# A change to a kernel

A Trainium2 kernel in Tile. Each change is traced through the code before it is run; then its result is given, and at the end why.

## The inputs

From the reference program:

~~~python
D_MODEL = 1024
BATCH = 1
SEQ = 512
DEPTH = 2
GRID_W = 64
CTX_LEN = 256
D_CONV = 512
CONV_K = 31
D_SSD = 512
SSD_HEADDIM = 64
SSD_HEADS = D_SSD // SSD_HEADDIM
SSD_GROUPS = 2
SSD_STATE = 128
SSD_CONV_K = 5
SSD_CHUNK = 128
D_BC = SSD_GROUPS * SSD_STATE
D_XBC = D_SSD + 2 * D_BC
D_MIX = D_CONV + D_SSD
D_IN = 2 * D_CONV + D_SSD + D_XBC + 2 * SSD_HEADS
MOE_GROUPS = 4
MOE_PER_GROUP = 4
N_EXPERTS = MOE_GROUPS * MOE_PER_GROUP
MOE_TOPK = 2
EXPERT_FF = 256
RMS_EPS = 1e-6
LN_EPS = 1e-5
kernel_name = "hymba_conformer_ssd_hmoe_prefix_dit"
_drawn_inputs = setup_inputs
def setup_inputs(seed: int = 0) -> dict:
    key = jax.random.key(seed)
    ks = iter(jax.random.split(key, 40))
    f32 = jnp.float32
    def nrm(shape, scale):
        return scale * jax.random.normal(next(ks), shape, f32)
    def gain(shape):
        return 1.0 + nrm(shape, 0.02)
    dt0 = jnp.exp(jax.random.uniform(next(ks), (DEPTH, 2, SSD_HEADS), f32,
                                     math.log(1e-3), math.log(1e-1)))
    return {
        "x": nrm((BATCH, SEQ, D_MODEL), 1.0),
        "c": nrm((BATCH, D_MODEL), 1.0),
        "ctx": nrm((BATCH, CTX_LEN, D_MODEL), 1.0),
        "c_ctx": nrm((D_MODEL,), 1.0),
        "w_ada": nrm((DEPTH, D_MODEL, 6 * D_MODEL), 0.5 * D_MODEL ** -0.5),
        "b_ada": nrm((DEPTH, 6 * D_MODEL), 0.02),
        "g_mix": gain((DEPTH, D_MODEL)),
        "g_ffn": gain((DEPTH, D_MODEL)),
        "w_in": nrm((DEPTH, D_MODEL, D_IN), D_MODEL ** -0.5),
        "conv_w": nrm((DEPTH, CONV_K, D_CONV), CONV_K ** -0.5),
        "conv_b": nrm((DEPTH, D_CONV), 0.02),
        "conv_ln_g": gain((DEPTH, D_CONV)),
        "conv_ln_b": nrm((DEPTH, D_CONV), 0.02),
        "ssd_conv_w": nrm((DEPTH, SSD_CONV_K, D_XBC), SSD_CONV_K ** -0.5),
        "ssd_conv_b": nrm((DEPTH, D_XBC), 0.02),
        "dt_bias": dt0 + jnp.log(-jnp.expm1(-dt0)),
        "a_log": jnp.log(jax.random.uniform(next(ks), (DEPTH, 2, SSD_HEADS), f32, 1.0, 16.0)),
        "d_skip": gain((DEPTH, SSD_HEADS)),
        "ssd_norm_g": gain((DEPTH, D_SSD)),
        "w_out": nrm((DEPTH, D_MIX, D_MODEL), D_MIX ** -0.5),
        "w_router_group": nrm((DEPTH, D_MODEL, MOE_GROUPS), D_MODEL ** -0.5),
        "b_router_group": nrm((DEPTH, MOE_GROUPS), 0.01),
        "w_router_expert": nrm((DEPTH, D_MODEL, N_EXPERTS), D_MODEL ** -0.5),
        "b_router_expert": nrm((DEPTH, N_EXPERTS), 0.01),
        "w_gate": nrm((DEPTH, N_EXPERTS, D_MODEL, EXPERT_FF), D_MODEL ** -0.5),
        "w_up": nrm((DEPTH, N_EXPERTS, D_MODEL, EXPERT_FF), D_MODEL ** -0.5),
        "w_down": nrm((DEPTH, N_EXPERTS, EXPERT_FF, D_MODEL), EXPERT_FF ** -0.5),
        "g_final": gain((D_MODEL,)),
    }
def setup_inputs(seed=0):
    import zlib
    import numpy as np
    out = dict(_drawn_inputs(seed))
    spreads = {}
    factors = {'ctx': 3.786,
     'c_ctx': 3.158,
     'g_mix': 3.989,
     'g_ffn': 3.431,
     'conv_b': 4.487,
     'conv_ln_g': 7.657,
     'conv_ln_b': 6.524,
     'ssd_conv_b': 4.738,
     'd_skip': 64.0,
     'ssd_norm_g': 6.37,
     'b_router_group': 8.0,
     'b_router_expert': 8.0,
     'g_final': 9.855}
    for name, (base, spread) in spreads.items():
        noise = np.random.default_rng([zlib.crc32(name.encode()), seed]).standard_normal(out[name].shape)
        drawn = base * np.exp(spread * noise) if base else spread * noise
        out[name] = jnp.asarray(drawn.astype(out[name].dtype))
    for name, factor in factors.items():
        out[name] = (out[name] * factor).astype(out[name].dtype)
    return out
~~~

## The kernel

This version passes the check below. Parts that the changes do not touch are left out, as marked.

~~~python
from contextlib import ExitStack, contextmanager
import concourse.bass as bass
import concourse.tile as tile
from concourse import mybir
from concourse.bass import ds
from concourse._compat import with_exitstack
F32 = mybir.dt.float32
F32R = mybir.dt.float32r
BF = mybir.dt.bfloat16
I32 = mybir.dt.int32
AF = mybir.ActivationFunctionType
OP = mybir.AluOpType
AX = mybir.AxisListType
PSUM = bass.MemoryType.PSUM
DRAM = bass.MemoryType.DRAM
P = 128
D = 1024
NL, NX = 512, 256
NT = NL + NX
K8 = 8
NE = 16
NH = 8
RMS_EPS = 1e-6
LN_EPS = 1e-5
NS = 3
CAPS = (([128] * NS, [208, 176, 160, 160, 144, 128, 112, 96, 96, 80, 80, 64, 48]),
        ([96] * NS, [160, 128, 112, 112, 96, 80, 80, 72, 72, 48, 48, 40, 40]))
ON_POOL = (2,)
MAXOV = (12, 11)
def bcast(src, offset, ap):
    return bass.AP(tensor=src.tensor, offset=src.offset + offset, ap=ap)
def places(caps):
# ... lines 33 to 35 left out
    for p in range(nd):
        seq.append((p, False, dyn[p]))
        k = -(-len(single) // (nd - p))
        seq += [(q, False, dyn[q]) for q in single[:k]]
# ... lines 40 to 42 left out
    for p, static, n in seq:
        out.append((p, static, b, 0, row, n))
        b += -(-n // P)
        row += n
# ... lines 47 to 51 left out
def hybrid_kernel(ctx: ExitStack, tc: tile.TileContext, x, c, ctxt, c_ctx, w_ada, b_ada, g_mix, g_ffn,
# ... lines 53 to 57 left out
    V, G, S, T = nc.vector, nc.gpsimd, nc.scalar, nc.tensor
    const = ctx.enter_context(tc.tile_pool(name="const", bufs=1))
    main = ctx.enter_context(tc.tile_pool(name="main", bufs=1))
    sml = ctx.enter_context(tc.tile_pool(name="sml", bufs=2))
    psum = ctx.enter_context(tc.tile_pool(name="psum", bufs=2, space=PSUM))
    dram = ctx.enter_context(tc.tile_pool(name="dram", bufs=1, space=DRAM))
    @contextmanager
    def behind(*inss):
        with ExitStack() as st:
            for ins in inss:
                st.enter_context(tc.issue_after(ins.ins))
            yield
    def mm_tile():
        return psum.tile([P, 1024], F32, name="mm")
    def tp_tile():
        return psum.tile([P, 512], F32, name="tp")
    def sm_tile():
        return psum.tile([P, 512], F32, name="sm")
    def chunk(src, i):
        return src[i * P:(i + 1) * P, :].rearrange("p (s f) -> p s f", s=2)
    def halves(t):
        return t.rearrange("p (s f) -> p s f", s=2)
    def load_x():
        t = main.tile([P, 2, 6, 512], F32, name="bigA")
        for src, c0, c1 in ((x, 0, 4), (ctxt, 4, 6)):
            for h in range(2):
                nc.sync.dma_start(out=t[:, h, c0:c1, :],
                                  in_=src[0].rearrange("(c p) (s f) -> s p c f", p=P, s=2)[h])
        return t
    start_stack = ExitStack()
    startp = start_stack.enter_context(tc.tile_pool(name="startp", bufs=1))
    crow = startp.tile([16, P], F32, name="crow")
    nc.sync.dma_start(out=crow[0:8, :], in_=c[0].rearrange("(k p) -> k p", p=P))
    nc.sync.dma_start(out=crow[8:16, :], in_=c_ctx.rearrange("(k p) -> k p", p=P))
    X = load_x()
    ones = const.tile([P, P], F32, name="ones")
    V.memset(ones, 1.0)
    inv512 = const.tile([P, P], F32, name="inv512")
    V.memset(inv512, 1.0 / 512.0)
    def tri(name, pat, cm, op, dt=F32):
        t = const.tile([P, P], dt, name=name)
        G.affine_select(out=t, in_=ones, pattern=[[pat, P]], compare_op=op, fill=0.0, base=0,
                        channel_multiplier=cm)
        return t
    ident = tri("ident", 1, -1, OP.is_equal)
    LE = tri("LE", 1, -1, OP.is_ge)
    GE = tri("GE", -1, 1, OP.is_ge)
    GT = tri("GT", -1, 1, OP.is_gt)
    LT = tri("LT", 1, -1, OP.is_gt)
    LEm, GEm = [const.tile([P, P], F32, name=n) for n in ("LEm", "GEm")]
    for dst, src in ((LEm, LE), (GEm, GE)):
        V.tensor_scalar(dst, src, src[:, 63:64], None, op0=OP.subtract)
    LTb = const.tile([P, P], BF, name="LTb")
    V.tensor_copy(LTb, LT)
    onesb = const.tile([P, P], BF, name="onesb")
    V.memset(onesb, 1.0)
    sel8 = const.tile([P, 4, 2], F32, name="sel8")
# ... lines 115 to 117 left out
    selsum = const.tile([P, 20], F32, name="selsum")
    tmp4 = startp.tile([P, 4, 20], F32, name="tmp4")
# ... lines 120 to 123 left out
    iota128 = const.tile([P, P], F32, name="iota128")
    G.iota(iota128, pattern=[[1, P]], base=0, channel_multiplier=0, allow_small_or_imprecise_dtypes=True)
    tokid = const.tile([P, 2, 6], F32, name="tokid")
    G.iota(tokid[:, 0], pattern=[[0, 6]], base=0, channel_multiplier=1, allow_small_or_imprecise_dtypes=True)
    G.iota(tokid[:, 1], pattern=[[1, 6]], base=0, channel_multiplier=0, allow_small_or_imprecise_dtypes=True)
    zrow = const.tile([P, 8], F32, name="zrow")
    V.memset(zrow, 0.0)
    w4 = const.tile([P, 4], F32, name="w4")
    for j in range(4):
        G.memset(w4[:, j:j + 1], float(8 >> j))
    exp0 = const.tile([P, 1], F32, name="exp0")
    S.activation(exp0, zrow[:, 0:1], AF.Exp)
    lg = const.tile([P, 6, 20], F32, name="lg")
    mhalf = const.tile([P, 8], F32, name="mhalf")
    V.memset(mhalf, -0.5)
    def columns(rows, n, name, pool=const):
        ps = sm_tile()
        T.transpose(ps[:, :n], rows, ident[:n, :n])
        t = pool.tile([P, n], F32, name=name)
        V.tensor_copy(t, ps[:, :n])
        return t
    ccol = columns(crow, 16, "ccol", startp)
    csil = startp.tile([P, 16], F32, name="csil")
    S.activation(csil, ccol, AF.Silu)
    cstat = const.tile([P, K8, 16, 2], F32, name="cstat")
    V.tensor_copy(cstat, csil.rearrange("p (s k) -> p k s", s=2)[:, :, None, :].to_broadcast([P, K8, 16, 2]))
    start_stack.close()
    dtb = const.tile([P, 2, 16], F32, name="dtb")
    alog = const.tile([P, 2, 16], F32, name="alog")
    dsk = const.tile([P, 2, 8], F32, name="dsk")
    rb = const.tile([P, 2, 2, 20], F32, name="rb")
    wr = const.tile([P, 2, K8, 32], F32, name="wr")
    pcol = const.tile([P, 120], F32, name="pcol")
    cwcol = [const.tile([P, 124], F32, name=f"cwcol{l}") for l in range(2)]
    av = const.tile([P, 2, 16], F32, name="av")
    half = const.tile([P, 2], F32, name="half")
# ... lines 160 to 162 left out
    block0, capv, rowsh = [const.tile([P, 2, 16], F32, name=n) for n in ("block0", "capv", "rowsh")]
# ... lines 164 to 169 left out
    def params():
        prow = main.tile([120, P], F32, name="t4", bufs=8)
# ... lines 172 to 174 left out
        cwrow = main.tile([124, 2, P], F32, name="t4", bufs=8)
# ... lines 176 to 196 left out
    def ada_steps(l, t):
        bt = main.tile([P, 512], F32, name="ad", bufs=3)
        nc.sync.dma_start(out=bt, in_=bcast(b_ada, l * 6144 + t * 2048, [[512, 4], [0, 32], [1, 512]]))
        gm = None
        if t != 1:
            gm = main.tile([P, 512], F32, name="ad", bufs=3)
            lo = 64 if t == 0 else 0
            V.memset(gm[64 - lo:128 - lo, :], 1.0)
            src = g_mix if t == 0 else g_ffn
            nc.sync.dma_start(out=gm[lo:lo + 64, :], in_=bcast(src, l * D, [[512, 2], [0, 32], [1, 512]]))
            V.tensor_scalar(bt[lo:lo + 64, :], bt[lo:lo + 64, :], 1.0, None, op0=OP.add)
        ps = sm_tile()
        for k in range(K8):
            w = main.tile([P, 2048], F32, name="wraw", bufs=3)
            nc.sync.dma_start(out=w, in_=w_ada[l, k * P:(k + 1) * P, t * 2048:(t + 1) * 2048])
            for j in range(4):
                T.matmul(ps[32 * j:32 * j + 32, :], cstat[:, k].rearrange("p r s -> p (r s)"),
                         w[:, j * 512:(j + 1) * 512], start=(k == 0), stop=(k == K8 - 1))
            if k < K8 - 1:
                yield
        sb = bt
        V.tensor_add(sb, ps, bt)
        if gm is not None:
            V.tensor_mul(sb, sb, gm)
        if t < 2:
            ps = sm_tile()
            for cc in range(4):
                T.matmul(ps[:, cc * 8:cc * 8 + 8], sb[:, cc * P:(cc + 1) * P],
                         sel8.rearrange("p j s -> p (j s)"), start=True, stop=True)
            at = const.tile([P, 4, 4, 2], F32, name="adaT")
            V.tensor_copy(at.rearrange("p c j s -> p (c j s)"), ps[:, 0:32])
        if t == 0:
            adaT[l] = at
        if t == 1:
            for s in range(2):
                for k in range(K8):
                    T.matmul(ps[:, 32 + 20 * s:52 + 20 * s], at[:, k % 4, 2 + k // 4, s:s + 1].to_broadcast([P, P]),
                             wr[:, l, k, 0:20], start=(k == 0), stop=(k == K8 - 1))
            V.tensor_add(rb[:, l], rb[:, l], ps[:, 32:72].rearrange("p (s e) -> p s e", s=2))
        if t > 0:
            ad = dram.tile([P, 512], F32, name=f"ada{l}{t}")
            nc.scalar.dma_start(out=ad, in_=sb)
            adad[l, t] = ad
        yield
    queue = []
    def ada_fill(n):
        while n and queue:
            if next(queue[0], "end") == "end":
                queue.pop(0)
            else:
                n -= 1
    def shift1(l, k, s):
        return adaT[l][:, k % 4, k // 4, s:s + 1]
    def gain1(l, k, s):
        return adaT[l][:, k % 4, 2 + k // 4, s:s + 1]
    def row_bcast(l, *which, tile=None):
        r = main.tile([P, 2, 2, 512], F32, name="wraw", bufs=3) if tile is None else tile
        for i, (t, jj, s) in enumerate(which):
            nc.sync.dma_start(out=r[:, i], in_=bcast(adad[l, t], (64 * jj + s) * 512,
                                                     [[0, P], [32 * 512, 2], [1, 512]]))
        return [r[:, i] for i in range(len(which))]
    def rstd_of(ss, n, width, eps):
        ms = sml.tile([P, 8], F32, name="ms")
        V.tensor_scalar(ms[:, :n], ss[:, :n], 1.0 / width, eps, op0=OP.mult, op1=OP.add)
        r = sml.tile([P, 8], F32, name="rstd")
        G.tensor_tensor(r[:, :n], ms[:, :n], mhalf[:, :n], op=OP.pow)
        return r
    streams = ((0, 4, 0, NL, 0), (4, 6, NL, NT, 1))
    def sumsq(src, ss, i):
        junk = main.tile([P, D], F32, name="t4", bufs=8)
        S.activation(halves(junk), src, AF.Square, accum_out=ss[:, i:i + 1])
    def big(q, dt=F32R):
        ts = (main.tile([P, K8, NL], dt, name=f"HL{q}"), main.tile([P, K8, NX], dt, name=f"HC{q}"))
        return lambda k, a, b: ts[0][:, k, a:b] if a < NL else ts[1][:, k, a - NL:b - NL]
    def modulate(src, n, hi, lo, scale, bias, mode):
        t = main.tile([P, 512], F32, name="ad", bufs=3)
        if mode == 0:
            V.tensor_scalar(t[:, :n], src, scale, bias, op0=OP.mult, op1=OP.add)
        else:
            S.activation(t[:, :n], src, AF.Identity, scale=scale, bias=bias)
        S.copy(hi, t[:, :n])
        (G if mode == 2 else V).tensor_sub(lo, t[:, :n], hi)
    def xcol(X, i, k):
        return X[:, k // 4, i, (k % 4) * P:(k % 4 + 1) * P]
    def norm_in(X, begin):
        ss = sml.tile([P, 8], F32, name="ss")
        for c0, c1, t0, t1, s in streams:
            for i in range(c0, c1):
                sumsq(X[:, :, i, :], ss, i)
            r = rstd_of(ss[:, c0:c1], c1 - c0, D, RMS_EPS)
            for i in range(c0, c1):
                V.tensor_scalar(X[:, :, i, :], X[:, :, i, :], r[:, i - c0:i - c0 + 1], None, op0=OP.mult)
        st = ExitStack()
        raw = st.enter_context(tc.tile_pool(name="rawp", bufs=1)).tile([P, K8, NT], F32, name="raw")
        for c0, c1, t0, t1, s in streams:
            for k in range(K8):
                ps = tp_tile()
                for i in range(c0, c1):
                    T.transpose(ps[:, (i - c0) * P:(i - c0 + 1) * P], xcol(X, i, k), ident)
                (S.copy if k % 2 else V.tensor_copy)(raw[:, k, t0:t1], ps[:, :t1 - t0])
        for _ in ada_steps(0, 0):
            pass
        begin()
        params()
        hh, hl = big(0), big(1)
        for k in range(K8):
            for d0, d1, s in ((0, NL, 0), (NL, NT, 1)):
                modulate(raw[:, k, d0:d1], d1 - d0, hh(k, d0, d1), hl(k, d0, d1),
                         gain1(0, k, s), shift1(0, k, s), 2 if s else 0)
        st.close()
        return hh, hl
    def norm_pair(h, i0, ready):
        dg = []
        for i in (i0, i0 + 1):
            junk = ready(i)
            ss = sml.tile([P, 8], F32, name="ss")
            S.activation(halves(junk), X[:, :, i, :], AF.Square, accum_out=ss[:, 0:1])
            r = rstd_of(ss, 1, D, RMS_EPS)
            d = main.tile([P, P], F32, name="diag", bufs=2)
            V.tensor_scalar(d, ident, r[:, 0:1], None, op0=OP.mult)
            dg.append(d)
        d0, d1, s = i0 * P, (i0 + 2) * P, i0 // 4
        for k in range(0, K8, 2):
            if i0 == 0:
                if k % 4 == 0:
                    pm = mm_tile()
                ps = pm[:, k % 4 * 256:k % 4 * 256 + 512]
            else:
                ps = (sm_tile if i0 == 2 and k >= 4 else tp_tile)()
            for j in range(4):
                T.matmul(ps[:, j * P:(j + 1) * P], xcol(X, i0 + j % 2, k + j // 2), dg[j % 2], start=True, stop=True)
            t = main.tile([P, 512], F32, name="ad", bufs=3)
            V.tensor_scalar(t[:, 0:256], ps[:, 0:256], gain1(1, k, s), shift1(1, k, s), op0=OP.mult, op1=OP.add)
            S.activation(t[:, 256:512], ps[:, 256:512], AF.Identity, scale=gain1(1, k + 1, s), bias=shift1(1, k + 1, s))
            t, ks = t.rearrange("p (k t) -> p k t", k=2), slice(k, k + 2)
            S.copy(h[0](ks, d0, d1), t)
            (G if s else V).tensor_sub(h[1](ks, d0, d1), t, h[0](ks, d0, d1))
    def load_w(src, c0, n, extra=None):
# ... lines 335 to 337 left out
        for k0 in range(0, K8, kper):
            t = main.tile([P, kper, w], F32, name="wp", bufs=2)
            r = src[k0 * P:(k0 + kper) * P]
            nc.sync.dma_start(out=t[:, :, :n], in_=r[:, c0:c0 + n].rearrange("(k p) n -> p k n", p=P))
            if extra is not None:
                nc.sync.dma_start(out=t[:, :, n:w],
                                  in_=r[:, extra:extra + 16].rearrange("(k p) n -> p k n", p=P))
            ts.append(t)
        return ts
    def split_w(raw, eng):
        parts = []
        kper = K8 // len(raw)
        for t in raw:
            hi = main.tile([P, kper, t.shape[2]], F32R, name="t4", bufs=8)
            lo = main.tile([P, kper, t.shape[2]], F32R, name="t4", bufs=8)
            S.copy(hi, t)
            eng.tensor_sub(lo, t, hi)
            parts.append((hi, lo))
        return [(lambda k, a, b, q=q: parts[k // kper][q][:, k % kper, a:b]) for q in range(2)]
    def weights(reqs, eng, first=()):
        raw = [load_w(*reqs[0])]
        nxt = None
        for i in range(len(reqs)):
            cur = nxt if nxt is not None else split_w(raw.pop(0), (*first, eng)[0])
            nxt = None
            if i + 1 < len(reqs):
                raw.append(load_w(*reqs[i + 1]))
                nxt = split_w(raw.pop(0), (*first[i + 1:], eng)[0])
            yield cur
    def mm3(dst, k, lh, ll, rh, rl):
        T.matmul(dst, lh, rh, start=(k == 0), stop=False)
        T.matmul(dst, lh, rl, start=False, stop=False)
        T.matmul(dst, ll, rh, start=False, stop=(k == K8 - 1))
    cts = (4, 5, 0, 1, 2, 3, 6, 7)
    def in_weights(l):
        wi = w_in[l]
        reqs = []
        for i in range(4):
            reqs += [(wi, 512 + P * i, P), (wi, P * i, P)]
        reqs += [(wi, 1024, 256, 2560)]
        reqs += [(wi, 1536 + P * ct, P) for ct in cts]
        reqs += [(wi, 1280, 256)]
        return weights(reqs, G, (V, V, V, V) if l else ())
    slotc = const.tile([P, 2, 6], I32, name="slotc")
    for l in range(2):
        last = l == 1
        stream = nxt_stream if last else in_weights(0)
        first = []
        if l == 0:
            hh, hl = norm_in(X, lambda: first.append(next(stream)))
            queue.extend(ada_steps(*lt) for lt in ((0, 1), (0, 2), (1, 0)))
        else:
            first.append(nxt_first)
            hh, hl = h1 = big(0), big(1)
            def ready(i):
                if i < 4:
                    pick_kept(i)
                    nc.sync.dma_start(out=chunk(xsave, i), in_=X[:, :, i, :])
                    return bufs[i % 2][0]
                return main.tile([P, D], F32, name="t4", bufs=8)
            norm_pair(h1, 0, ready)
            norm_pair(h1, 2, ready)
            for i in (4, 5):
                fetch(i)
                combine(i)
                pick_kept(i)
            moe_stack.close()
            queue.extend(ada_steps(*lt) for lt in ((1, 1), (1, 2)))
        mix_stack = ExitStack()
        mixp = mix_stack.enter_context(tc.tile_pool(name=f"mix{l}", bufs=1, reuse_waits="tile"))
        def vtile():
            t = mixp.tile([P, 4, NT], F32, name="v")
            return [t[:, i] for i in range(4)]
        vt = vtile()
        for n, b in (("Y", 3), ("t2", 2)):
            mixp.tile([P, 512], F32, name=n, bufs=b)
        dtr, dts, dA, ncum = [mixp.tile([P, 2, 6, 8], F32, name=n) for n in ("dtr", "dts", "dA", "ncum")]
        ex = mixp.tile([P, 3, 2, 6, 8], F32, name="ex")
        BT = mixp.tile([P, 2, NT], F32, name="BT")
        CT = mixp.tile([P, 2, NT], F32, name="CT")
        def proj_T(wh, wl, full):
            ps = mm_tile()
            for k in range(K8):
                for t0, t1 in ((0, NL), (NL, NT))[:2 if full else 1]:
                    mm3(ps[:, t0:t1], k, wh(k, 0, P), wl(k, 0, P),
                        hh(k, t0, t1), hl(k, t0, t1))
            return ps
        ng = NL if last else NT
        for i in range(4):
            wh, wl = first.pop() if first else next(stream)
            ps = proj_T(wh, wl, not last)
            S.activation(vt[i][:, :ng], ps[:, :ng], AF.Sigmoid)
            ada_fill(1)
            wh, wl = next(stream)
            ps = proj_T(wh, wl, not last)
            V.tensor_mul(vt[i][:, :ng], ps[:, :ng], vt[i][:, :ng])
            if last and i == 2:
                norm_pair(h1, 4, ready)
            ada_fill(2)
        xz = main.tile([P, 2, 6, 512], F32, name="bigA")
        xs, zs = xz[:, 0], xz[:, 1]
        def z_chunk(half, i, wh, wl):
            n = 272 if half == 0 else 256
            only_dt = last and i >= 4
            if only_dt and half == 1:
                return
# ... lines 444 to 452 left out
            if half == 0:
                V.tensor_add(dtr[:, :, i, :], ps[:, 256:272].rearrange("p (d h) -> p d h", d=2),
                             dtb[:, l].rearrange("p (d h) -> p d h", d=2))
        wh, wl = next(stream)
        for i in range(6):
            z_chunk(0, i, wh, wl)
# ... lines 459 to 461 left out
        spt = main.tile([P, 512], F32, name="ad", bufs=3)
# ... lines 463 to 477 left out
        cumd = dram.tile([96, P], F32, name=f"cumd{l}")
        def decays():
# ... lines 480 to 489 left out
            cumT = main.tile([P, 512], F32, name="ad", bufs=3)
            V.tensor_scalar(cumT[0:96, 0:P], pt[0:96, 0:P], -1.0, None, op0=OP.mult)
            nc.sync.dma_start(out=cumd, in_=cumT[0:96, 0:P])
        def t2_tile():
            return mixp.tile([P, 512], F32, name="t2", bufs=2)
        def hbc(t, d, c, n):
            return t[:, d, c, :, None].to_broadcast([P, NH, n])
        def hview(t):
            return t.rearrange("p (h q) -> p h q", h=NH)
        def xbc_tile(ct):
            wh, wl = next(stream)
            full = not (last and ct >= 6)
            ps = proj_T(wh, wl, full)
            xpt = main.tile([P, 776], F32, name="t4", bufs=8)
# ... lines 504 to 510 left out
            xa = main.tile([P, 772], F32, name="t4", bufs=8)
# ... lines 512 to 541 left out
        def rest():
            for ct in cts[6:]:
                xbc_tile(ct)
                yield
            wh, wl = next(stream)
            for i in range(6):
                z_chunk(1, i, wh, wl)
                if i % 2:
                    yield
            n = 4 if last else 6
            S.activation(zs[:, :n, 256:512], zs[:, :n, 256:512], AF.Silu)
            yield
        ada_fill(99)
        left = rest()
        def fill(n):
            for _ in range(n):
                next(left, None)
        def tapc(k, ct):
            return cwcol[l][:, k * 4 + ct:k * 4 + ct + 1]
        acc = mixp.tile([P, 4, NT], F32, name="acc")
# ... lines 562 to 579 left out
        def conv_ctx(ct, eng):
            src, dst = vt[ct], acc[:, ct]
            eng.tensor_scalar(dst[:, NL:NT], src[:, NL:NT], tapc(15, ct), None, op0=OP.mult)
            for k in range(31):
                o = k - 15
                if o == 0:
                    continue
                a0, a1 = NL + max(0, -o), NT - max(0, o)
                eng.scalar_tensor_tensor(dst[:, a0:a1], src[:, a0 + o:a1 + o], tapc(k, ct), dst[:, a0:a1],
                                         op0=OP.mult, op1=OP.add)
        def conv_ctx2(ct):
# ... lines 591 to 593 left out
            for k in range(31):
# ... lines 595 to 598 left out
                t = mixp.tile([P, 512], F32, name="Y", bufs=3).rearrange("p (c t) -> p c t", c=2)
                for j in range(2):
                    S.mul(t[:, j, a0:a1], vt[ct + j][:, NL + a0 + o:NL + a1 + o], tapc(k, ct + j))
                G.tensor_add(dst[:, :, NL + a0:NL + a1], dst[:, :, NL + a0:NL + a1], t[:, :, a0:a1])
        if not last:
            for ct in ON_POOL:
                conv_ctx2(ct)
        for ct in range(4):
            conv_lat(ct, V)
            if not last and ct - ct % 2 not in ON_POOL:
                conv_ctx(ct, V)
        def ln_steps():
# ... lines 611 to 617 left out
            pm = mm_tile()
            for t0, t1 in ((0, NL), (NL, NT))[:1 if last else 2]:
                T.matmul(pm[:, t0:t1], inv512, sq[:, t0:t1], start=True, stop=True)
            V.tensor_tensor(acc[:, :, :ng], acc[:, :, :ng], pm[:, None, :ng].to_broadcast([P, 4, ng]), op=OP.subtract)
# ... lines 622 to 641 left out
        ln = ln_steps()
        ln_fill = lambda: next(ln, None)
        ln_fill()
        ln_fill()
        sng = main.tile([P, 512], F32, name="ad", bufs=3)
        nc.sync.dma_start(out=sng, in_=bcast(ssd_norm_g, l * 512, [[0, P], [1, 512]]))
        Sb, Sa, Sc = [main.tile([P, 4, 512], F32, name="wraw", bufs=3) for _ in range(3)]
# ... lines 649 to 652 left out
        for c in (4, 5, 0, 3, 1, 2):
            xw = main.tile([P, 2, 512], F32, name="t4", bufs=8)
# ... lines 655 to 670 left out
        for i in range(1, 5):
            for d in range(2):
                c0, c1 = chain[d][i - 1], chain[d][i]
                t = mixp.tile([P, 512], F32, name="Y", bufs=3)
# ... lines 675 to 681 left out
        def prep(c):
            for d in range(2):
                e = E[c % 2][d]
                nc.sync.dma_start(out=e.rearrange("p h q -> p (h q)"),
                                  in_=bcast(cumd, (d * 48 + c * 8) * P, [[0, P], [1, NH * P]]))
                G.affine_select(out=e, in_=e, pattern=[[0, NH], [(1, -1)[d], P]],
                                compare_op=OP.is_ge, fill=-1e30, base=0, channel_multiplier=(-1, 1)[d])
                for h in range(NH):
                    S.activation(e[:, h, :], e[:, h, :], AF.Exp, bias=ncum[:, d, c, h:h + 1])
        def scores(c):
# ... lines 692 to 697 left out
            for d in dirs:
                H = St[prev[d][c]][d]
# ... lines 700 to 706 left out
            Y = mixp.tile([P, 512], F32, name="Y", bufs=3)
# ... lines 708 to 713 left out
        def inside(c, Y):
# ... lines 715 to 727 left out
            ss = sml.tile([P, 8], F32, name="ss")
# ... lines 729 to 731 left out
        def turn_y(c, Y):
            pt = tp_tile()
            for f in range(4):
                T.transpose(pt[:, f * P:(f + 1) * P], Y[:, f * P:(f + 1) * P], ident)
            p3 = pt.rearrange("p (f t) -> p f t", f=4)
            ks = slice(4, 8)
            S.copy(mh(ks, c * P, (c + 1) * P), p3)
            V.tensor_sub(ml(ks, c * P, (c + 1) * P), p3, mh(ks, c * P, (c + 1) * P))
        for _ in ln:
            pass
        mh, ml = big(0), big(1)
        act_streams = streams[:1 if last else 2]
        def out_weights(n4):
            raw, hi, lo = [], [], []
            if n4 == 2:
                t2 = main.tile([P, 2, 4, 256], F32R, name="wraw", bufs=3)
            for h in range(2):
                raw.append(main.tile([P, 4, 256], F32, name="wp", bufs=2))
                nc.sync.dma_start(out=raw[h], in_=w_out[l][512 * h:512 * h + 512, 256 * n4:256 * n4 + 256]
                                  .rearrange("(k p) n -> p k n", p=P))
            for h in range(2):
                if n4 == 2:
                    hi.append(t2[:, h])
                    t = mixp.tile([P, 2, NT], F32R, name=("BT", "CT")[h])
                    lo.append(t.rearrange("p a b -> p (a b)")[:, :1024].rearrange("p (k n) -> p k n", k=4))
                else:
                    hi.append(main.tile([P, 4, 256], F32R, name="t4", bufs=8))
                    lo.append(main.tile([P, 4, 256], F32R, name="t4", bufs=8))
# ... lines 760 to 762 left out
        def residual(i):
            src = (chunk(xsave, i) if last else chunk(x[0], i)) if i < 4 else chunk(ctxt[0], i - 4)
            nc.sync.dma_start(out=X1[:, :, i, :], in_=src)
        def out_proj(n4, w, i0):
# ... lines 767 to 773 left out
            t = main.tile([P, 2, 256], F32, name="ad", bufs=3)
# ... lines 775 to 780 left out
        K3 = mixp.tile([P, 3, NH, P], F32, name="v")
        E = ((K3[:, 0], K3[:, 1]), (K3[:, 2], Sc[:, 2:4].rearrange("p a (h q) -> p (a h) q", q=P)))
        def split_conv(cts):
            for ct in cts:
                for t0, t1 in ((0, NL), (NL, NT))[:1 if last else 2]:
                    S.copy(mh(ct, t0, t1), acc[:, ct, t0:t1])
                    (V if ct % 2 else G).tensor_sub(ml(ct, t0, t1), acc[:, ct, t0:t1], mh(ct, t0, t1))
        prep(0)
        split_conv(range(4))
        acc2 = mixp.tile([P, 3, 2, 512], F32, name="acc")
# ... lines 791 to 812 left out
        for u in units + [(n4, ws[n4], c - 1) for n4 in range(2)]:
            out_proj(*u)
        nchk = 4 if last else 6
        ntok = nchk * P
        h2d = dram.tile([ntok, D], F32, name=f"h2d{l}")
        mods = [row_bcast(l, (2, 0, st[4]), (1, 1, st[4])) for st in act_streams]
        hTs = [main.tile([P, 4, 256], F32, name="t4", bufs=8) for _ in range(2)]
        class Pair:
            def __init__(self, i0):
                self.i0, (self.gr, self.sr) = i0, mods[i0 // 4]
                if (nchk - i0) % 4:
                    x = [main.tile([P, D], F32, name="wp", bufs=2) for _ in range(2)]
                    self.x = [(t[:, 0:512], t[:, 512:1024]) for t in x]
                else:
                    self.x = [[mixp.tile([P, 512], F32, name=n, bufs=b) for _ in range(2)] for n, b in (("t2", 2), ("Y", 3))]
                self.ss = sml.tile([P, 2, 3], F32, name="ss3")
                self.pg = None
            def scale(self, n):
                h, f0, f1 = ((0, 0, 512), (1, 0, 256), (1, 256, 512))[n]
                for j, x in enumerate(self.x):
                    xc = X1[:, h, self.i0 + j, f0:f1]
                    V.tensor_mul(x[h][:, f0:f1], xc, self.gr[:, h, f0:f1])
                    junk = main.tile([P, 512], F32, name="ad", bufs=3)
                    S.activation(junk[:, f0:f1], xc, AF.Square, accum_out=self.ss[:, j, n:n + 1])
            def norm(self):
                ms = sml.tile([P, 2], F32, name="ms2")
                V.tensor_reduce(ms, self.ss, axis=AX.X, op=OP.add)
                self.r = rstd_of(ms, 2, D, RMS_EPS)
            def store(self):
                for j, x in enumerate(self.x):
                    i = self.i0 + j
                    for h in range(2):
                        V.scalar_tensor_tensor(x[h], x[h], self.r[:, j:j + 1], self.sr[:, h], op0=OP.mult, op1=OP.add)
                        nc.scalar.dma_start(out=h2d[i * P:(i + 1) * P, h * 512:(h + 1) * 512], in_=x[h])
# ... lines 847 to 860 left out
            def finish(self):
                lT = main.tile([P, 512], F32, name="ad", bufs=3)
                self.last_copy = S.copy(lT[:, 0:256], self.pg[:, 0:256])
                pt = tp_tile()
                for j in range(2):
                    T.matmul(pt[:, j * 20:(j + 1) * 20], lT[:, j * P:(j + 1) * P], selsum, start=True, stop=True)
                for j in range(2):
                    V.scalar_tensor_tensor(lg[:, self.i0 + j, :], pt[:, j * 20:(j + 1) * 20], self.r[:, j:j + 1],
                                           rb[:, l, self.i0 // 4, :], op0=OP.mult, op1=OP.add)
# ... lines 870 to 886 left out
        moep = moe_stack.enter_context(tc.tile_pool(name=f"moe{l}", bufs=1, reuse_waits="tile"))
        items, M_x = places(CAPS[l]), MAXOV[l]
        size = [min(P, n - j) for *_, n in items[:-2] for j in range(0, n, P)]
        nrow = sum(size)
        size.append(P)
        NB = len(size)
        nblk = NB + M_x
        nst = NB * P
        ysl = dram.tile([nrow + 1, D], F32, name=f"ysl{l}")
        nc.sync.dma_start(out=ysl[nrow:nrow + 1, :].rearrange("o (p k) -> (o p) k", p=P), in_=zrow)
        def part(m, q):
            if m % 2 == 0 or q == 0:
                j = q if m % 2 == 0 else 0
                if m % 2 == 0:
                    t, td = main.tile([P, 4096], F32R, name=f"HL{q}"), main.tile([P, 2048], F32R, name=f"HC{q}")
                    gu = [t[:, 0:2048], t[:, 2048:4096]]
                else:
                    gu = [main.tile([P, 2048], F32R, name="wraw", bufs=3) for _ in range(2)]
                    td = main.tile([P, 2048], F32R, name="wraw", bufs=3)
                return gu, [td[:, 0:1024], td[:, 1024:2048]]
            t = moep.tile([P, 4096], F32R, name="C01")
            return [t[:, 0:2048], t[:, 2048:4096]], [main.tile([P, D], F32R, name="wp", bufs=2) for _ in range(2)]
        def load_piece(e, j, place=None):
            t = moep.tile([P, D], F32, name=f"raw{j if place is None else place}")
            w = (w_gate, w_up, w_down)[j // 2]
            src = w[l][e] if isinstance(e, int) else w[l][ds(e, 1)].rearrange("a r f -> (a r) f")
            src = src.rearrange("(p k) f -> p k f", p=P)
            n = src.shape[1] // 2
            nc.sync.dma_start(out=t.rearrange("p (k f) -> p k f", k=n), in_=src[:, n * (j % 2):n * (j % 2) + n, :])
            return t
        raw, parts, gu, dn = {}, {}, {}, {}
        raw[0] = [load_piece(0, j) for j in range(6)]
        before = moep.tile([P, 16, 16], F32, name="before")
        G.affine_select(out=before, in_=ones[:, 0:1, None].to_broadcast([P, 16, 16]), pattern=[[1, 16], [-1, 16]],
                        compare_op=OP.is_gt, fill=0.0, base=0, channel_multiplier=0)
        if last:
            grow = row_bcast(l, (2, 1, 0), tile=X1[:, :, 4:5, :].rearrange("p h c f -> p c h f"))
            nc.sync.dma_start(out=X1[:, :, 5, :], in_=bcast(g_final, 0, [[0, P], [512, 2], [1, 512]]))
# ... lines 925 to 927 left out
        def rt(name, *shape, dt=F32):
            return moep.tile([P, *shape], dt, name=name)
        C = nchk
        L4, L16 = lg[:, :C, 0:4], lg[:, :C, 4:20]
        w4c = w4[:, None, :].to_broadcast([P, C, 4])
        def bc4(t):
            return t[:, :, None].to_broadcast([P, C, 4])
        def largest(out, vals):
            V.tensor_reduce(out, vals, axis=AX.X, op=OP.max)
            return out
# ... lines 938 to 962 left out
        OH = rt("OH", 2, C, 16)
# ... lines 964 to 994 left out
        TW = rt("TW", 2 * C, NS, 5, dt=BF)
        V.tensor_mul(TW, OH.rearrange("p q c e -> p (q c) e")[:, :, 0:NS, None].to_broadcast([P, 2 * C, NS, 5]),
                     tv[:, :, None, :].to_broadcast([P, 2 * C, NS, 5]))
        def token_weight(pt, n, idx, cw):
            p3 = pt[:, :5 * n].rearrange("p (b v) -> p b v", v=5)
            tid = rt(f"tid{n}", n)
            V.tensor_scalar(tid, p3[:, :, 1], 128.0, None, op0=OP.mult)
            V.tensor_tensor(idx, tid, p3[:, :, 0], op=OP.add)
            return V.tensor_reduce(cw, p3[:, :, 2:5], axis=AX.X, op=OP.add)
# ... lines 1004 to 1007 left out
        for e in range(NS):
            RK = main.tile([P, C, P], BF, name="t4", bufs=8)
# ... lines 1010 to 1015 left out
        def split_load(i, engs, nxt, pieces=range(6)):
            if pieces[0] == 0:
                parts[i] = [part(i, q) for q in range(2)]
                gu[i], dn[i] = [p[0] for p in parts[i]], [p[1] for p in parts[i]]
                raw[i + 1] = []
            for j in pieces:
                r, eng = raw[i][j], engs[j]
                hi, lo = [p[0][j // 2][:, j % 2 * D:(j % 2 + 1) * D] if j < 4 else p[1][j % 2] for p in parts[i]]
                S.copy(hi, r)
                eng.tensor_sub(lo, r, hi)
                if nxt is not None:
                    raw[i + 1].append(load_piece(nxt, j))
        gathered = []
        def gather(icol, n=P):
            xg = main.tile([P, D], F32, name="t4", bufs=8)
            gathered.append(G.indirect_dma_start(out=xg[:n], out_offset=None, in_=h2d,
                                                 in_offset=bass.IndirectOffsetOnAxis(ap=icol[:n], axis=0)))
            return xg
        def turned(xg, n=P):
            xg3 = xg.rearrange("t (p k) -> t k p", k=K8)
            for h in range(2):
                pt = tp_tile()
                for k in range(4):
                    T.transpose(pt[:, k * P:k * P + n], xg3[:n, 4 * h + k, :], ident[:n, :n])
                yield slice(4 * h, 4 * h + 4), pt.rearrange("p (k t) -> p k t", k=4)[:, :, :n]
        def turn(xg, n):
            xh, xl = [main.tile([P, K8, P], F32R, name="t4", bufs=8)[:, :, :n] for _ in range(2)]
            for ks, pt in turned(xg, n):
                S.copy(xh[:, ks, :], pt)
                V.tensor_sub(xl[:, ks, :], pt, xh[:, ks, :])
            return xh, xl
        def swiglu(ph, wcol, n=P):
            hid = main.tile([P, 512], F32, name="ad", bufs=3)[:n, 0:256]
            S.activation(hid, ph[:n, 0:256], AF.Silu)
            V.scalar_tensor_tensor(hid, hid, wcol[:n], ph[:n, 256:512], op0=OP.mult, op1=OP.mult)
            return hid
        def up(w, xT, ph, q, n):
            xh, xl = xT
            for k in range(K8):
                fs = slice(k * 256, (k + 1) * 256)
                mm3(ph[:n, q * 256:(q + 1) * 256], k, xh[:, k, :], xl[:, k, :], w[0][q][:, fs], w[1][q][:, fs])
        def turned_hid(hid, n=P):
            pt = sm_tile()
            h3 = hid.rearrange("t (p k) -> t k p", k=2)
            for k in range(2):
                T.transpose(pt[:, k * P:k * P + n], h3[:, k, :], ident[:n, :n])
            return pt[:, 0:256].rearrange("p (k t) -> p k t", k=2)[:, :, :n]
        def turn_hid(hid, n):
            pt = turned_hid(hid, n)
            hT = main.tile([P, 2, 2, P], F32R, name="ad", bufs=3)[:, :, :, :n]
            S.copy(hT[:, 0], pt)
            V.tensor_sub(hT[:, 1], pt, hT[:, 0])
            return hT
        def down(w, hT, b, part=None):
# ... lines 1070 to 1077 left out
            if part is not None:
                kept.append(py)
                return
            y = main.tile([P, D], F32, name="t4", bufs=8)
            if last:
                for h in range(2):
                    V.tensor_mul(y[:n, h * 512:(h + 1) * 512], py[:n, h * 512:(h + 1) * 512], grow[0][:n, h, :])
# ... lines 1085 to 1088 left out
        def expert(i):
            p, static = items[i][:2]
            return p if static else nc.sync.value_load(eidi[0:1, p:p + 1], min_val=NS, max_val=NE - 1)
        def slots():
            n = NE - NS
            sqPO = main.tile([P, 2, 16, 16], F32, name="ad", bufs=3)
# ... lines 1095 to 1103 left out
            eid = moep.tile([1, 16], F32, name="eid")
            V.tensor_mul(sq[0:1], PO[0:1].rearrange("o e p -> o p e"), iota128[0:1, None, :16].to_broadcast([1, 16, 16]))
            V.tensor_reduce(eid, sq[0:1], axis=AX.X, op=OP.add)
            eidi = moep.tile([1, 16], I32, name="eidi")
# ... lines 1108 to 1125 left out
            SL = rt("SL", C, 16)
# ... lines 1127 to 1130 left out
            OHS = sq[:, :2 * C, :].rearrange("p (q c) e -> p q c e", q=2)
# ... lines 1132 to 1143 left out
        def slot_tokens():
            RK = [main.tile([P, C, P], BF, name="t4", bufs=8) for q in range(2)]
# ... lines 1146 to 1148 left out
            BO = main.tile([P, 2 * C, nblk], BF, name="ad", bufs=3)
            V.tensor_tensor(BO, iota128[:, None, :nblk].to_broadcast([P, 2 * C, nblk]),
                            bf.rearrange("p q c -> p (q c)")[:, :, None].to_broadcast([P, 2 * C, nblk]), op=OP.is_equal)
            BV = main.tile([P, 2 * C, nblk, 5], BF, name="t4", bufs=8)
# ... lines 1153 to 1164 left out
            eb = moep.tile([1, M_x + 1], F32, name="eb")
            ebc = moep.tile([1, M_x, 16], F32, name="ebc")
# ... lines 1167 to 1171 left out
            ebi = moep.tile([1, M_x + 1], I32, name="ebi")
            V.tensor_copy(ebi, eb)
            idxd = dram.tile([M_x, P], I32, name=f"idxd{l}")
            cwd = dram.tile([M_x, P], F32, name=f"cwd{l}")
            ebd = dram.tile([M_x, 1], I32, name=f"ebd{l}")
# ... lines 1177 to 1190 left out
        def overflow():
            nrun = nc.values_load(ebi[0:1, M_x:M_x + 1], min_val=0, max_val=M_x)
            with tc.For_i(0, nrun) as i:
                ic = moep.tile([P, 1], I32, name="icl")
                nc.sync.dma_start(out=ic, in_=idxd[ds(i, 1)].rearrange("a p -> p a"))
                wc = moep.tile([P, 1], F32, name="wcl")
                nc.sync.dma_start(out=wc, in_=cwd[ds(i, 1)].rearrange("a p -> p a"))
                ec = moep.tile([1, 1], I32, name="ecl")
                nc.sync.dma_start(out=ec, in_=ebd[ds(i, 1)])
                e = nc.sync.value_load(ec[0:1, 0:1], min_val=0, max_val=NE - 1)
                w6 = [load_piece(e, j) for j in range(4)]
                xT = main.tile([P, K8, P], F32, name="t4", bufs=8)
                y = gather(ic[:, 0:1])
                for ks, pt in turned(y):
                    V.tensor_copy(xT[:, ks, :], pt)
                ph = sm_tile()
                for q in range(2):
                    for k in range(K8):
                        T.matmul(ph[:, q * 256:(q + 1) * 256], xT[:, k, :], w6[2 * q + k // 4][:, k % 4 * 256:(k % 4 + 1) * 256],
                                 start=(k == 0), stop=(k == K8 - 1))
                w6 += [load_piece(e, j, j - 4) for j in (4, 5)]
                hT = main.tile([P, 512], F32, name="ad", bufs=3)
                V.tensor_copy(hT[:, 0:256].rearrange("p (k t) -> p k t", k=2), turned_hid(swiglu(ph, wc[:, 0:1])))
                py = mm_tile()
                for h in range(2):
                    for k in range(2):
                        T.matmul(py[:, h * 512:(h + 1) * 512], hT[:, k * P:(k + 1) * P], w6[4 + k][:, h * 512:(h + 1) * 512],
                                 start=(k == 0), stop=(k == 1))
                V.tensor_copy(y, py)
                icf = moep.tile([P, 1], F32, name="icf")
                V.tensor_copy(icf, ic)
                for c0, c1, t0, t1, s in act_streams:
                    for j in range(c0, c1):
                        pick = moep.tile([P, P], F32, name="pick")
                        V.tensor_scalar(pick, iota128, icf[:, 0:1], float(-j * P), op0=OP.subtract, op1=OP.is_equal)
                        py = mm_tile()
                        for h in range(2):
                            T.matmul(py[:, h * 512:(h + 1) * 512], pick, y[:, h * 512:(h + 1) * 512], start=True, stop=True)
                        t = xT.rearrange("p k t -> p (k t)")
                        V.tensor_mul(halves(t), halves(py), grow[s])
                        V.tensor_add(X1[:, :, j, :], X1[:, :, j, :], halves(t))
        bufs = {}
        def fetch(i):
            if i == 2:
                bufs["HL"] = main.tile([P, 4, D], F32, name="HL1")
            ts = [bufs["HL"][:, 2 * (i - 2) + q] if i in (2, 3) else moep.tile([P, D], F32, name=f"raw{2 * (i % 4) + q}")
                  for q in range(2)]
            for q, t in enumerate(ts):
                G.indirect_dma_start(out=t, out_offset=None, in_=ysl,
                                     in_offset=bass.IndirectOffsetOnAxis(ap=slotc[:, q, i:i + 1], axis=0))
            bufs[i] = ts
        def combine(i, last=last):
            ya, yb = bufs[i]
            (G if i % 2 else V).tensor_add(ya, ya, yb)
            if not last:
                V.tensor_mul(halves(ya), halves(ya), grow[i // 4])
            V.tensor_add(X1[:, :, i, :], X1[:, :, i, :], halves(ya))
        def pick_kept(i):
            py = mm_tile()
            for h in range(2):
                T.matmul(py[:, h * 512:(h + 1) * 512], pick[:, i, :], yk[i // 4][:, h * 512:(h + 1) * 512], start=True, stop=True)
            V.tensor_add(X1[:, :, i, :], X1[:, :, i, :], halves(py))
        for n, (i, b, new) in enumerate(units):
            second = i == NE - 1
            if b + 2 == NS:
                idx, cw, ebi, idxd, cwd, ebd = slot_tokens()
            if b + 2 < NB:
                xgs[b + 2] = col(b + 2)
            if n == len(units) - 2:
                cwk = rt("cwk", 2)
                V.tensor_mul(cwk, cw[:, b:b + 1].to_broadcast([P, 2]), half)
            ph = sm_tile()
            up(gu[i], xT, ph, 0, size[b])
            hT = turn_hid(hid, size[prev[1]]) if n else None
            nxT = turn(xgs.pop(b + 1), size[b + 1]) if b + 1 < NB else None
            up(gu[i], xT, ph, 1, size[b])
            if b + 1 < NB:
                xT = nxT
                wcol = (cw0 if b < NS else cw)[:, b:b + 1]
            else:
                wcol = cwk[:, int(second):int(second) + 1]
            hid = swiglu(ph, wcol, size[b])
            if n:
                down(dn[prev[0]], hT, prev[1], 0 if second else None)
            if new and i + 1 < NE:
                with behind(*([routed] if i == 0 else [])):
                    split_load(i + 1, (V, V, G, G, V, V) if i else (G, G, G, G, V, V), expert(i + 2) if i + 2 < NE else None)
            prev = (i, b)
            if i == NE - 2:
                if not last:
                    grow = []
                    for st in act_streams:
                        t = moep.tile([P, D], F32, name=f"raw{4 + st[4]}")
                        grow += row_bcast(l, (2, 1, st[4]), tile=t.rearrange("p (o h f) -> p o h f", o=1, h=2))
                overflow()
                for c in range(4):
                    fetch(c)
                pick = main.tile([P, nchk, P], F32, name="t4", bufs=8)
                idf = rt("idf", 1)
                V.tensor_copy(idf, idx[:, NB - 1:NB])
                for c in range(nchk):
                    V.tensor_scalar(pick[:, c], iota128, idf[:, 0:1], float(-c * P), op0=OP.subtract, op1=OP.is_equal)
        down(dn[NE - 1], turn_hid(hid, P), NB - 1, 1)
        for c in range(4):
            combine(c)
        yk = []
        for st in act_streams:
            t = main.tile([P, D], F32, name="t4", bufs=8)
            for h in range(2):
                V.tensor_mul(t[:, h * 512:(h + 1) * 512], kept[0][:, h * 512:(h + 1) * 512], grow[st[4]][:, h, :])
            yk.append(t)
        if not last:
            nxt_stream = in_weights(1)
            nxt_first = next(nxt_stream)
            xsave = dram.tile([NL, D], F32, name="xsave")
        X = X1
    for i in range(4):
        pick_kept(i)
        o = bufs[i][0]
        ss = sml.tile([P, 8], F32, name="ss")
        S.activation(halves(o), X[:, :, i, :], AF.Square, accum_out=ss[:, 0:1])
        r = rstd_of(ss, 1, D, RMS_EPS)
        V.scalar_tensor_tensor(halves(o), X[:, :, i, :], r[:, 0:1], X[:, :, 5, :], op0=OP.mult, op1=OP.mult)
        nc.sync.dma_start(out=out[0, i * P:(i + 1) * P, :], in_=o)
    moe_stack.close()
_INS = ["x", "c", "ctx", "c_ctx", "w_ada", "b_ada", "g_mix", "g_ffn", "w_in", "conv_w", "conv_b",
        "conv_ln_g", "conv_ln_b", "ssd_conv_w", "ssd_conv_b", "dt_bias", "a_log", "d_skip", "ssd_norm_g",
        "w_out", "w_router_group", "b_router_group", "w_router_expert", "b_router_expert",
        "w_gate", "w_up", "w_down", "g_final"]
_OUTS = [((1, 512, 1024), "float32")]
def kernel(**inputs):
    import numpy as _np
    import concourse.bacc as _bacc
    import concourse.tile as _tile
    from concourse import mybir as _mybir
    from concourse.bass_utils import run_bass_kernel_spmd as _run
    nc = _bacc.Bacc("TRN2", target_bir_lowering=False, num_devices=1)
    arrays, args = {}, []
    for name in _INS:
        a = _np.ascontiguousarray(inputs[name])
        arrays[f"in_{name}_dram"] = a
        args.append(nc.dram_tensor(f"in_{name}_dram", a.shape, _mybir.dt.from_np(a.dtype), kind="ExternalInput").ap())
    for i, (shape, dtype) in enumerate(_OUTS):
        dt = _mybir.dt.from_np(_np.dtype(dtype))
        args.append(nc.dram_tensor(f"out_{i}_dram", shape, dt, kind="ExternalOutput").ap())
    with _tile.TileContext(nc, schedule_with_timeline_sim=True) as tc:
        hybrid_kernel(tc, *args)
    r = _run(nc, [arrays], core_ids=[0])
    got = tuple(r.results[0][f"out_{i}_dram"] for i in range(len(_OUTS)))
    return got[0]
~~~

## The check

Each version is built for the chip and then run in the instruction-level simulator with its race detector on. The run must end, and the outputs must be finite and agree with the reference within bounds. A version can fail by a data race, a semaphore race, a deadlock, NaN or inf, wrong values, a read of memory that it has not written, or a refusal by the build. The simulator fills memory that was never written with NaN and refuses most reads of bytes that still belong to an earlier tile. Tile gives a tile its slot at its first write; tiles of one tag take their slots in the order in which the code first writes them, while other ready work may be reordered; a deadlock over slots is found when the kernel is built.

## Change 1, to the kernel above

~~~diff
--- before.py
+++ after.py
@@ -1282,7 +1282,6 @@
                     for st in act_streams:
                         t = moep.tile([P, D], F32, name=f"raw{4 + st[4]}")
                         grow += row_bcast(l, (2, 1, st[4]), tile=t.rearrange("p (o h f) -> p o h f", o=1, h=2))
-                overflow()
                 for c in range(4):
                     fetch(c)
                 pick = main.tile([P, nchk, P], F32, name="t4", bufs=8)
@@ -1299,6 +1298,7 @@
             for h in range(2):
                 V.tensor_mul(t[:, h * 512:(h + 1) * 512], kept[0][:, h * 512:(h + 1) * 512], grow[st[4]][:, h, :])
             yk.append(t)
+        overflow()
         if not last:
             nxt_stream = in_weights(1)
             nxt_first = next(nxt_stream)
~~~

### Trace

1. Hunk 1 deletes `overflow()` from the `i == NE - 2` branch. There it stood after `grow` was loaded (tags `raw4`, `raw5` when not last) and before `for c in range(4): fetch(c)`.
   Hunk 2 puts the same call after the `yk` loop and before `in_weights(1)`. Touched are the moep tags `raw0`..`raw3`, main tags `t4`, `ad`, PSUM `mm`, `sm`, `tp`, and the accumulator `X1`.

2. Arithmetic order on `X1`. Both `combine` and `overflow` add into `X1[:, :, j, :]`, and `pick_kept` adds later still. Sums commute up to rounding, and Tile tracks the accesses to `X1`. `ysl` is not written in the loop body, so `fetch` and `combine` lose no data by running earlier. This closes on the `V.tensor_add(X1..., halves(t))` line.

3. Are the operands of the moved loop still alive? `ebi`, `idxd`, `cwd`, `ebd` come from `slot_tokens()` at `b + 2 == NS`, long before. `grow` sits in `raw4`/`raw5` when l = 0, and in `X1[:, :, 4:5, :]` when l = 1. The loop loads only `raw0`..`raw3` (pieces 4 and 5 are placed at 0 and 1), so `grow` is not displaced. The name `pick` inside `overflow` is a local and does not rebind the outer one. Each has its writer.

4. PSUM tag `mm`, 2 slots. `kept[0]` holds one slot until `yk` is formed; the call now follows that read, so the slot is free. The loop's `py` tiles use the two slots in turn. No cycle here.

5. Tag `t4`, 8 slots. Live at the new place for l = 0: outer `pick` (1) and `yk` (2). The loop adds `xT` and `y`, making 5. That fits.

6. Tags `raw0`..`raw3`, moep with `bufs=1`. `fetch(0)` takes `raw0`, `raw1`; `fetch(1)` takes `raw2`, `raw3`; `fetch(2)` and `fetch(3)` use `HL1`. The old order on `raw0` was: loop pieces (0, then 4), then `bufs[0][0]`. The new order is: `bufs[0][0]`, then loop pieces 0 and 4. Is `bufs[0][0]` finished when the loop wants the slot? `combine(0)` reads it, but that is not its last use.

7. Last layer (l = 1). After the layer loop the code runs `pick_kept(i)`, `o = bufs[i][0]`, then `S.activation(halves(o), X[:, :, i, :], ...)`, the `scalar_tensor_tensor` into `halves(o)`, and the DMA of `o` to `out`. For i = 0 that is the `raw0` tile, for i = 1 the `raw2` tile. These accesses read `X`, which is `X1`, after the loop's `V.tensor_add(X1[:, :, j, :], ...)` for j = 0 and 1.

8. The waits for `raw0`, written out: the loop's `load_piece(e, 0)` needs the sole `raw0` slot; the slot is released once all accessors of `bufs[0][0]` are done; one accessor is the final `S.activation` with i = 0; it reads `X[:, :, 0, :]`, which the loop must update first; that update needs the matmuls fed by `w6[0]`, which is the piece waiting for the slot. The wait returns to its start.

9. Layer 0 meets the same thing earlier. `ready(i)` in layer 1 returns `bufs[i % 2][0]` as junk for i < 4, and `norm_pair` writes it with `S.activation(halves(junk), X[:, :, i, :], AF.Square, ...)`. `X` is the same `X1`, so the junk writes on `raw0` (i = 0, 2) and `raw2` (i = 1, 3) come after the layer-0 loop's additions. The loop's first load of `raw0` is waiting for them.

10. Could the late accesses run before the loop instead? They follow the loop in the code and depend on `X1` values that it writes, so no reordering is legal. The trip count `nrun` is read at run time, so the loop body is scheduled whether or not any overflow block exists. A zero count does not remove the allocation.

11. Could the tile be freed early and the late write be refused as stale? Release is tied to the tile's accessors, and the late ones are part of the traced program, so the slot stays held. How `reuse_waits="tile"` treats this is not printed; that leaves a small share for another form of failure.

12. Weighing: data, PSUM and `t4` close. The `raw0`/`raw2` slot cycle is certain on every schedule, first met at the layer-0 loop. The forecast is a deadlock over slots, found while building.

Verdict before the run: it deadlocks (chance of passing: 4 in 100).

### Result

The version deadlocked.

~~~text
DeadlockException: Deadlock detected!
Tile wp_7252 (needed by I-7253, InstDMACopy from kernel.py::341) is waiting for a slot of tag 'wp' (without tag= or offset=, a tile's tag is its name) of pool 'main' (bufs=2); all of that tag's slots are held by wp_7026, wp_7032.
Tile wraw_7328 (needed by I-7329, InstDMACopy from kernel.py::211) is waiting for a slot of tag 'wraw' (without tag= or offset=, a tile's tag is its name) of pool 'main' (bufs=3); all of that tag's slots are held by wraw_7246, wraw_7284, wraw_7290.
Tile raw0_6922 (needed by I-6895, BassTileLoopBlock from kernel.py::1193) is waiting for a slot of tag 'raw0' (without tag= or offset=, a tile's tag is its name) of pool 'moe0' (bufs=1); all of that tag's slots are held by raw0_6736.
If the tiles on a line above must be live at the same time, raise bufs= for their tag or give some of them another tag.
  line 1336, in kernel: with _tile.TileContext(nc, schedule_with_timeline_sim=True) as tc:
~~~

## Trying a fix

Steps 6 and 9 found it: raw0_6922, wanted by loop I-6895 in pool moe0, waits on raw0_6736, the fetched tile that layer 1 reuses as junk. The loop needs other slots; HL0 and HC0 are finished after expert 14, with room for all six pieces.

~~~diff
--- before.py
+++ after.py
@@ -908,5 +908,5 @@
             return [t[:, 0:2048], t[:, 2048:4096]], [main.tile([P, D], F32R, name="wp", bufs=2) for _ in range(2)]
         def load_piece(e, j, place=None):
-            t = moep.tile([P, D], F32, name=f"raw{j if place is None else place}")
+            t = moep.tile([P, D], F32, name=f"raw{j}") if place is None else place
             w = (w_gate, w_up, w_down)[j // 2]
             src = w[l][e] if isinstance(e, int) else w[l][ds(e, 1)].rearrange("a r f -> (a r) f")
@@ -1199,5 +1199,7 @@
                 nc.sync.dma_start(out=ec, in_=ebd[ds(i, 1)])
                 e = nc.sync.value_load(ec[0:1, 0:1], min_val=0, max_val=NE - 1)
-                w6 = [load_piece(e, j) for j in range(4)]
+                wgu = main.tile([P, 4, D], F32, name="HL0")
+                wdn = main.tile([P, 2, D], F32, name="HC0")
+                w6 = [load_piece(e, j, wgu[:, j]) for j in range(4)]
                 xT = main.tile([P, K8, P], F32, name="t4", bufs=8)
                 y = gather(ic[:, 0:1])
@@ -1209,5 +1211,5 @@
                         T.matmul(ph[:, q * 256:(q + 1) * 256], xT[:, k, :], w6[2 * q + k // 4][:, k % 4 * 256:(k % 4 + 1) * 256],
                                  start=(k == 0), stop=(k == K8 - 1))
-                w6 += [load_piece(e, j, j - 4) for j in (4, 5)]
+                w6 += [load_piece(e, j, wdn[:, j - 4]) for j in (4, 5)]
                 hT = main.tile([P, 512], F32, name="ad", bufs=3)
                 V.tensor_copy(hT[:, 0:256].rearrange("p (k t) -> p k t", k=2), turned_hid(swiglu(ph, wc[:, 0:1])))
~~~

HL0 and HC0 last held expert 14's weights, whose matmuls precede the loop, and layer 1's `big(0)` writes them only afterwards. Four pieces fill 4096 floats and two fill 2048, exactly the tags' sizes, so no space is added. The wp and wraw waits look like followers of the blocked loop. The remaining risk is a second slot cycle or a race around the loop that the first fault hid; it weighs little. Chance of passing: 82 in 100.

The patched version passed the check.

The run confirms that the patch cures the fault: the loop block no longer asks for a `raw0` slot, and the `wp` and `wraw` waits went with it. The moved `overflow()` stays where the change put it, so none of the change is given up. Both layers' loops were built; how many passes either made is not shown, no hunk was tested alone, and the patched version was not run on a chip.

## Why change 1 failed

The rule, from the code and the message: a tag with `bufs=1` cannot pass to a newer tile while the older tile still has an access that depends on the newer one. Before the change `overflow()` preceded `fetch(c)`, so the loop's pieces had used and left their slots before the fetched tiles came.

On a chip. The build stops while the instructions are being ordered, so no program exists and nothing reaches a chip.

The trace in hindsight. Steps 6 to 10 decided it, and they rest on printed lines. Step 9 names the instance that the build met, and step 12 ranked layer 0 first. Step 7's cycle through `o = bufs[i][0]` is a second instance that the message does not reach; the patched version removes it as well, because the loop takes `HL0` and `HC0` in both layers. Step 11's doubt about `reuse_waits="tile"` is settled: the slot stayed held. The `wp` and `wraw` waits were not foreseen. Step 1's list leaves out the loop's own moep tags `icl`, `wcl`, `ecl`, `icf` and `pick`; the message names none of them. Step 4's `kept` tile is allocated in left-out lines of `down`, so its `mm` tag is not shown.

To carry over. When a block that allocates from a tag is moved behind tiles that fill that tag's slots (one tile where `bufs=1`), follow each older tile to its last access, including reuse as scratch in a later layer or after the loop, and check whether that access depends on the moved block's result.
